# A change to a kernel

A Trainium2 kernel in raw Bass. Each change is traced through the code before it is run; then its result is given, and at the end why.

## The inputs

From the reference program:

~~~python
D_MODEL = 1024
BATCH = 1
SEQ = 128
DEPTH = 2
DEC_BATCH = 1
DEC_SEQ = 256
PAST_LEN = 128
GRID_W = 64
HEAD_DIM = 64
A_HEADS = 4
A_KV = 2
WINDOW = 128
B_HEADS = 4
B_KV = 2
Q_BLOCK = 128
ROPE_THETA = 10000.0
ROPE_QUARTER = HEAD_DIM // 4
SSM_HEADS = 8
SSM_HEAD_DIM = 64
D_SSM = SSM_HEADS * SSM_HEAD_DIM
SSM_GROUPS = 2
SSM_STATE = 64
CONV_W = 3
CHUNK = 128
XBC_DIM = D_SSM + 2 * SSM_GROUPS * SSM_STATE
D_MIX = A_HEADS * HEAD_DIM + B_HEADS * HEAD_DIM + D_SSM
IN_SIZES = (A_HEADS * HEAD_DIM, A_KV * HEAD_DIM, A_KV * HEAD_DIM,
            B_HEADS * HEAD_DIM, B_KV * HEAD_DIM, B_KV * HEAD_DIM,
            D_SSM, XBC_DIM, 2 * SSM_HEADS)
D_IN = (A_HEADS + 2 * A_KV + B_HEADS + 2 * B_KV) * HEAD_DIM + D_SSM + XBC_DIM + 2 * SSM_HEADS
N_EGROUPS = 4
EXPERTS_PER_GROUP = 4
N_EXPERTS = N_EGROUPS * EXPERTS_PER_GROUP
TOP_K_IN_GROUP = 2
D_EXPERT = 256
EPS = 1e-6
kernel_name = 'hymba_prefix_diffusion_step'
f32 = jnp.float32
~~~

The reference program's inputs, by name, type and shape:

~~~text
x_prompt: float32 [1, 128, 1024]
x_sample: float32 [1, 256, 1024]
cache_a_k: float32 [1, 2, 128, 2, 64]
cache_a_v: float32 [1, 2, 128, 2, 64]
cache_b_k: float32 [1, 2, 128, 2, 64]
cache_b_v: float32 [1, 2, 128, 2, 64]
state_ssm_fwd: float32 [1, 2, 8, 64, 64]
state_ssm_bwd: float32 [1, 2, 8, 64, 64]
c: float32 [1, 1024]
c_ctx: float32 [1024]
norm1_g: float32 [2, 1024]
norm2_g: float32 [2, 1024]
final_norm_g: float32 [1024]
w_ada: float32 [2, 1024, 6144]
b_ada: float32 [2, 6144]
w_in: float32 [2, 1024, 2320]
a_sink: float32 [2, 4]
q_norm_g: float32 [2, 64]
k_norm_g: float32 [2, 64]
conv_w: float32 [2, 3, 768]
conv_b: float32 [2, 768]
dt_bias: float32 [2, 2, 8]
a_log: float32 [2, 2, 8]
d_skip: float32 [2, 8]
ssm_norm_g: float32 [2, 512]
w_out: float32 [2, 1024, 1024]
w_router_group: float32 [2, 1024, 4]
b_router_group: float32 [2, 4]
w_router_expert: float32 [2, 1024, 16]
b_router_expert: float32 [2, 16]
w_gate: float32 [2, 16, 1024, 256]
w_up: float32 [2, 16, 1024, 256]
w_down: float32 [2, 16, 256, 1024]
~~~

## The kernel

This version passes the check below. Parts that the changes do not touch are left out, as marked.

~~~python
from contextlib import ExitStack
import numpy as np
import concourse.bass as bass
from concourse import mybir
from concourse.alu_op_type import AluOpType as ALU
ACT = mybir.ActivationFunctionType
F32 = mybir.dt.float32
F32R = mybir.dt.float32r
BF16 = mybir.dt.bfloat16
I32 = mybir.dt.int32
AX = mybir.AxisListType
P = 128
DEPTH, D, SEQ, DEC = 2, 1024, 128, 256
KD = D // P
TILES = (SEQ + DEC) // P
TOK = TILES * P
HD = 64
NH, NKV = 4, 2
SH, SG, DS = 8, 2, 512
XBC, DT = 768, 16
DT_PAD = 32
D_IN = 2320
OFF_B, OFF_Z, OFF_XBC, OFF_DT = 512, 1024, 1536, 2304
NG, EPG, FE = 4, 4, 256
NE = NG * EPG
EPS = 1e-6
SCALE = HD ** -0.5
# ... lines 28 to 33 left out
PARTS = 6
# ... lines 35 to 39 left out
N_PROW = 92
T_DTB, T_AL, T_DSK, T_SINK, T_BG, T_BE, T_GQK = 0, 16, 32, 40, 44, 48, 64
N_TAB = T_GQK + 6 * HD
# ... lines 43 to 45 left out
R_PICK = R_EIGHT + DT
N_PCOL = R_PICK + 2 * (NG + NE)
AT_TAB = 0
AT_WR = AT_TAB + DEPTH * N_TAB
# ... lines 50 to 65 left out
    key = np.arange(DEC)[None, :]
# ... lines 67 to 90 left out
def parameters(i):
    t = np.zeros((P, N_PARAMS), np.float32)
    tab = t[:, AT_TAB:AT_WR].reshape(P, DEPTH, N_TAB)
# ... lines 94 to 98 left out
        for name, at in (("dt_bias", T_DTB), ("a_log", T_AL), ("d_skip", T_DSK), ("a_sink", T_SINK),
                         ("b_router_group", T_BG), ("b_router_expert", T_BE)):
# ... lines 101 to 114 left out
BLOCKS = [(m, t) for m in range(TILES) for t in range(2)]
HEADS = [(m, t, kv, i) for m, t in BLOCKS for i in range(2) for kv in range(NKV)]
PAIRS = len(HEADS) // 2
# ... lines 118 to 167 left out
def layer_steps(l):
# ... lines 169 to 182 left out
    at = heads.index(("scores", 2))
    heads[at:at] = [("ssm_off", 1)]
    at = heads.index(("scores", 3))
    heads[at:at] = [("ssm_off", 2)]
    at = heads.index(("scale", PAIRS - 1)) + 1
    heads[at:at] = [("wsplit", 0)]
    at = heads.index(("scores", 2))
# ... lines 190 to 209 left out
    at = experts.index(("combine",))
    experts[at:at] = ahead[4:]
    if ahead:
        at = experts.index(("weights", 0))
        experts[at:at] = [("ada_turn", l + 1, 0)]
    if l + 1 in ROUNDED:
        at = experts.index(("turn_hid", 0, NE - 1))
# ... lines 217 to 219 left out
def build(nc, a, a_out):
# ... lines 221 to 263 left out
        return key[0] in ("w_hi", "h_hi")
# ... lines 265 to 269 left out
    for n, key in enumerate(pieces):
        if key in late:
# ... lines 272 to 279 left out
        if key in held_by:
# ... lines 281 to 283 left out
        elif key in [("ada", x, 1, k) for x in ROUNDED for k in (2, 3)]:
# ... lines 285 to 294 left out
        for n, key in enumerate(more_pieces):
            key = (key[0], l, *key[1:])
            place[key], in_slot[key] = more_slots[n % len(more_slots)], n // len(more_slots) + 1
    with ExitStack() as ctx:
        def sb(name, shape, dt=F32, c=ctx):
            return c.enter_context(nc.sbuf_tensor(name, shape, dt))[:]
# ... lines 301 to 307 left out
                n[0] += 1
                return n[0]
            return more
        xT = sb("xT", [P, KD, TOK])
# ... lines 312 to 317 stand in the diff
            hT_lo = sb("hT_lo", [P, KD, TOK], F32R, c=shared)
            ring_r = sb("ring_r", [P, RING, PIECE], F32R, c=shared)
        with ExitStack() as shared:
            sb("ring_front", [P, KD * TOK + H_AT * PIECE], c=shared)
            hT_hi = sb("hT_hi", [P, KD, TOK], F32R, c=shared)
# ... lines 323 to 328 left out
        tab = par[:, AT_TAB:AT_WR].rearrange("p (l n) -> p l n", l=DEPTH)
# ... lines 330 to 337 left out
        amul = sb("amul", [P, DEPTH, 2, KD, 2])
        eps_col = sb("eps_col", [P, 1])
        sides = sb("sides", [P, 2, P], F32R)
        ones = sb("ones", [P, P])
# ... lines 342 to 348 stand in the diff
        def c_(name, n=P):
            return const[:, C_AT[name]:C_AT[name] + n]
        mix = ExitStack()
        with mix:
            row = sb("row", [P, TILES, 1024], c=mix)
            with ExitStack() as after_gate:
                m_hi = sb("m_hi", [P, 4, TOK], F32R, c=after_gate)
            z = sb("z", [P, TILES, DS], c=mix)
            with ExitStack() as after_scan:
                o_lo = sb("o_lo", [P, 4, TOK], F32R, c=after_scan)
            xbc = sb("xbc", [P, 6, TOK], c=mix)
            with ExitStack() as after_scores:
                o_hi = sb("o_hi", [P, 4, TOK], F32R, c=after_scores)
            with ExitStack() as ahead_of_qk:
                w_hi0 = sb("w_hi0", [P, PIECE], F32R, c=ahead_of_qk)
            qkT = sb("qkT", [P, 6, TOK], c=mix)
            with ExitStack() as ahead_of_state:
# ... lines 366 to 373 left out
            dtd = sb("dtd", [P, TILES, SH], c=mix)
            skip = sb("skip", [P, TILES, SH], c=mix)
            cbd = sb("cbd", [P, 32], c=mix)[:, 0:2]
            with ExitStack() as shared_late:
                pT = sb("pT", [P, 2, NKV, 3, 2, P], c=shared_late)
                oT = sb("oT", [P, 4, TOK], c=shared_late)
            with ExitStack() as ahead_of_masks:
                h_f = sb("h_f", [P, KD, TOK], c=ahead_of_masks)
            ud = sb("ud", [P, 2, 2, SH, P], F32R, c=mix)
            da_hi = sb("da_hi", [P, TILES, DT], F32R, c=mix)
            da_lo = sb("da_lo", [P, TILES, DT], c=mix)
            mm = sb("mm", [P, SH, P], c=mix)
            cbw = sb("cbw", [P, SH, P], c=mix)
            hin = sb("hin", [P, 2, 2 * P], c=mix)
            tmp = sb("tmp", [P, 3, DS], c=mix)
            stout = sb("stout", [P, 2, 4, HD], c=mix)
            dts = sb("dts", [P, TILES, DT], c=mix)
# ... lines 391 to 399 stand in the diff
        with moe:
            splits.append(sb("split2", [P, 2, PIECE], F32R, c=moe))
            h_hi = sb("h_hi", [P, TILES, KD, P], F32R, c=moe)
            h_lo = sb("h_lo", [P, TILES, KD, P], F32R, c=moe)
            sel = sb("sel", [P, TILES, NG, P], F32R, c=moe)
            with ExitStack() as ahead_of_gather:
# ... lines 406 to 408 left out
            with ExitStack() as ahead_of_gather:
# ... lines 410 to 444 left out
        const_in, pcol_in, par_in = (sem(n) for n in ("const_in", "pcol_in", "par_in"))
        x_in = [sem(f"x_in{half}") for half in range(2)]
        dve_step, act_step, pool_step = (sem(n) for n in ("dve_step", "act_step", "pool_step"))
# ... lines 448 to 450 left out
        setup_act, setup_dve = sem("setup_act"), sem("setup_dve")
        sig, per = {}, {}
        dve_steps, act_steps, pool_steps = counter(), counter(), counter()
# ... lines 454 to 460 stand in the diff
        more_full = [[sem(f"more{l}_bank{b}_full") for b in range(7)] for l in range(DEPTH)]
        more_read = [[sem(f"more{l}_bank{b}_read") for b in range(8)] for l in range(DEPTH)]
        more_ring = [{b: sem(f"more{l}_ring{b}_full") for b in more_slots} for l in range(DEPTH)]
        more_units = [sem(f"more{l}_units_spent") for l in range(DEPTH)]
        more_sig = [{n: sem(f"more{l}_{n}") for n in ("sel", "sgl", "yhi", "whi", "wlo", "hthi", "sq", "fold")} for l in range(DEPTH)]
# ... lines 466 to 470 left out
        more_fills, more_reads = [[0] * 8 for _ in range(DEPTH)], [[0] * 8 for _ in range(DEPTH)]
        more_units_count = [counter() for _ in range(DEPTH)]
# ... lines 473 to 478 left out
        def fill(key, b=None):
# ... lines 480 to 492 left out
        def bank(key):
            return psum[:, uses[key][0], :]
        def filled(key):
            return full_sem(key), 1
        def full(key):
            return full_sem(key), uses[key][1]
        def was_read(key):
            return read_sem(key), 1
# ... lines 501 to 523 left out
        def in_hi(l, name):
            return sig["in_hi"], per["in_hi"] * l + IN_HI[l][name]
        def in_lo(l, name):
# ... lines 527 to 556 left out
        def _(pe):
            ident = c_("ident")
            def ada(l, t, k):
# ... lines 560 to 568 left out
                if k == KD - 1:
                    last.then_inc(*filled(key))
# ... lines 571 to 573 left out
            def ada_turn(l, t):
# ... lines 575 to 578 left out
                last.then_inc(*filled(("adaT", l, t)))
            def keep(key, n, b):
                pe.wait_ge(*fill(key, b))
                for i in range(n):
                    last = pe.matmul(bank(key), ident_b, mask_b.rearrange("p b k -> p (b k)"), start=True, stop=True,
                                     skip_group_check=True)
                    if i == n - 2:
                        last.then_inc(*filled(key))
                last.then_inc(*was_read(key))
            def sums(l, n):
# ... lines 589 to 596 left out
                last.then_inc(*filled(key))
# ... lines 598 to 600 left out
            def first(j):
# ... lines 602 to 609 left out
                last.then_inc(*filled(key))
                used_with(key, key)
            def first_turn(j):
# ... lines 613 to 615 left out
                for i in range(2):
                    last = pe.matmul(psum[:, 7, 2 * i:2 * i + 2], ada_rows[:, i * P:(i + 1) * P], pcol[:, R_QUADS:R_QUADS + 2],
                                     start=True, stop=True, skip_group_check=True)
                last.then_inc(*filled(key))
# ... lines 620 to 622 left out
            def dt_rows(l):
                pe.wait_ge(*taken(("dtT", l)))
                pe.wait_ge(*fill(("dt", l), uses["dtT", l][0]))
                dst = bank(("dt", l))[:, TOK:TOK + TILES * DT]
                for m in range(TILES):
# ... lines 628 to 633 stand in the diff
                pe.wait_ge(sig["shift_wr"], per["shift_wr"] * l + 1)
                pe.wait_ge(*fill(key, 5))
                dst = bank(key)
                pe.matmul(dst[:, 0:n], ones, shift_sum.rearrange("p j n -> p (j n)"), start=True, stop=True, skip_group_check=True)
                for j in range(2):
                    last = pe.transpose(dst[0:96, (1 + j) * P:(2 + j) * P], shift_in[:, j, :].bitcast(F32), ident)
                last.then_inc(*filled(key))
            def router(l, c):
# ... lines 642 to 646 left out
                pe.matmul(dst[:, 0:TOK], wr_x[:, c, :, :].rearrange("p b n -> p (b n)"), x_hi[:, c % 2, :], start=(c == 0),
                          stop=(c == KD - 1), skip_group_check=True)
                last = pe.matmul(dst[0:64, 0:TOK], wr_x[:, c, 0:2, :].rearrange("p b n -> p (b n)"), x_lo[:, c % 2, :], start=False,
                                 stop=(c == KD - 1), skip_group_check=True)
                last.then_inc(*(filled(key) if c == KD - 1 else (sig["routed"], 1)))
            def moe(l, kind, arg):
                if kind == "weights":
# ... lines 654 to 663 left out
                    last.then_inc(*filled(("cwT", l, p)))
                    for g in range(NG):
# ... lines 666 to 669 left out
                        last.then_inc(*filled(("selT", l, p, g)))
# ... lines 671 to 676 left out
                    last.then_inc(*filled(("cwg", l, p)))
                elif kind == "gather":
# ... lines 679 to 681 left out
                    for n in range(KD * arg[1], KD * (arg[1] + 1)):
# ... lines 683 to 697 left out
                        last.then_inc(*filled(("xg", l, p, t, i)))
# ... lines 699 to 771 left out
            for l in range(DEPTH):
                for step in STEPS[l]:
# ... lines 774 to 782 left out
                    elif kind == "xbc":
# ... lines 784 to 786 left out
                        for i in range(KD // 2):
# ... lines 788 to 792 left out
                            for kk in range(2):
# ... lines 794 to 807 left out
                                if k % 4 == 3:
                                    for q in range(4):
                                        at = k - 3 + q
# ... lines 811 to 879 left out
                    elif kind == "turn_qk":
# ... lines 881 to 884 left out
                        for t in range(2):
                            pe.wait_ge(*fill(("qkT", l, m, t)))
                            dst = bank(("qkT", l, m, t))
                            for i in range(3):
                                at = t * OFF_B + i * P
                                last = pe.transpose(dst[:, i * P:(i + 1) * P], row[:, m, at:at + P], ident)
                            last.then_inc(*filled(("qkT", l, m, t)))
                    elif kind == "ssm_in":
# ... lines 893 to 903 left out
                        for g in range(2):
# ... lines 905 to 909 left out
                            last.then_inc(*filled(("bg1" if g else "bg", l, m)))
                        if m == 0:
# ... lines 912 to 919 left out
                            last.then_inc(*filled(("cum", l)))
                    elif kind == "seg":
# ... lines 922 to 924 left out
                        for g in range(2):
                            pe.wait_ge(*fill(("seg", l, m, g)))
# ... lines 927 to 932 left out
                            last.then_inc(*filled(("seg", l, m, g)))
                    elif kind == "ssm_y":
                        m = arg[0]
                        for g in range(2):
                            pe.wait_ge(*taken(("seg", l, m, g)))
# ... lines 938 to 945 left out
                        last.then_inc(*filled(("ydiag", l, m)))
# ... lines 947 to 962 left out
                        last.then_inc(*filled(("state", l, m)))
                    elif kind == "ssm_off":
# ... lines 965 to 967 left out
                        for g in range(2):
# ... lines 969 to 974 left out
                                                 src[g * 64:g * 64 + 64, :], start=True, stop=True)
                            last.then_inc(*filled(("yoff", l, m, g)))
                    elif kind == "scores":
# ... lines 978 to 983 stand in the diff
                                    pe.wait_ge(*taken(("qkT", l, mq, tq)))
                        m, t, _, i = HEADS[2 * v]
                        for kv in range(NKV):
                            pe.wait_ge(*fill(("scores", l, 2 * v + kv)))
                        dsts = [bank(("scores", l, 2 * v + kv)) for kv in range(NKV)]
                        half = [slice(kv * 64, kv * 64 + 64) for kv in range(NKV)]
                        keys = slice(0, P) if m == 0 else slice(P, TOK)
                        width = P if m == 0 else DEC
# ... lines 992 to 999 stand in the diff
                                                 ckT[half[kv], l, t, :], start=False, stop=True,
                                                 skip_group_check=True)
                                if t == 1:
                                    last.then_inc(*filled(("scores", l, 2 * v + kv)))
# ... lines 1004 to 1012 stand in the diff
                        for u in (2 * v, 2 * v + 1):
# ... lines 1014 to 1020 stand in the diff
                        m, t = BLOCKS[b]
                        for u in range(4 * b, 4 * b + 4):
                            pe.wait_ge(*taken(("turn", l, u)))
                        pe.wait_ge(*fill(("values", l, b)))
                        dst = bank(("values", l, b))
                        chunks = 1 if m == 0 else 3
                        for c in range(chunks):
                            for kv in range(NKV):
                                at = t * OFF_B + 384 + kv * HD
                                v = row[:, 0 if m == 0 else 1 + c, at:at + HD] if c < 2 else \
                                    cv[:, l, t, kv * HD:(kv + 1) * HD]
                                last = pe.matmul(dst[kv * 64:kv * 64 + 64, 0:2 * P], v,
                                                 pT[:, b % 2, kv, c, :, :].rearrange("p i q -> p (i q)"),
                                                 start=(c == 0), stop=(c == chunks - 1))
                        last.then_inc(*filled(("values", l, b)))
                    elif kind == "turn_mix":
                        pe.wait_ge(sig["yn"], per["yn"] * l + 1)
                        for c in range(4, KD):
                            pe.wait_ge(*fill(("mix", l, c)))
# ... lines 1040 to 1042 left out
                            last.then_inc(*filled(("mix", l, c)))
                    elif kind == "wout":
                        for n, (half, part) in enumerate(OUT_UNITS):
                            pe.wait_ge(sig["mlo"], per["mlo"] * l + n + 1)
                            if half == 0:
                                if part:
                                    for k in range(4, KD):
                                        pe.wait_ge(*taken(("mix", l, k)))
                                else:
                                    pe.wait_ge(sig["olo"], per["olo"] * l + 1)
                            hi, lo = out_parts(n)
                            a_hi, a_lo = (m_hi, m_lo) if part else (o_hi, o_lo)
                            for c in range(4 * half, 4 * half + 4):
# ... lines 1056 to 1064 left out
                                if not part:
                                    last.then_inc(*filled(("wout", l, c)))
# ... lines 1067 to 1084 left out
                    elif kind == "hshift":
# ... lines 1086 to 1088 left out
                        pe.matmul(bank(("hrow", l, m, half)), std_r[0:96, m * P:(m + 1) * P],
                                  blk[0:96, 1 if m else 0, 4 * half:4 * half + 4, :].rearrange("p c n -> p (c n)"), start=False,
                                  stop=True, skip_group_check=True).then_inc(*filled(("hrow", l, m, half)))
# ... lines 1092 to 1099 left out
                    elif kind == "logits":
# ... lines 1101 to 1104 left out
                        for m in range(TILES):
                            at = R_PICK + (n if m else 0)
# ... lines 1107 to 1140 left out
        def _(sp):
# ... lines 1142 to 1144 left out
            def load(key):
                dst = slot(key)
                kind, l, at = key[0], key[1], key[2:]
# ... lines 1148 to 1214 left out
        def _(act):
# ... lines 1216 to 1250 left out
            def masked_rest(m):
                for d, tri in enumerate(("incl_f", "incl_b")):
                    for h in range(SH):
                        ins = act.activation(ud[:, 1, d, h, :], c_(tri), ACT.Copy,
                                             scale=da_lo[:, m, SH * d + h:SH * d + h + 1])
# ... lines 1256 to 1286 left out
            def norm(l, n):
# ... lines 1288 to 1300 left out
                for c in range(KD):
                    act.wait_ge(sig["hx"], per["hx"] * (l - 1) + (1, 2, 3, 3, 4, 4, 4, 4)[c])
                    for j, part in ((0, slice(0, P)), (1, slice(P, TOK))):
                        ins = act.activation(hT_hi[:, c, part], hT[:, c, part], ACT.Identity, scale=amul[:, l, 0, c, j:j + 1],
                                             bias=mods[:, l, SH1 + c, j:j + 1])
# ... lines 1306 to 1363 left out
            for l in range(DEPTH):
                for step in STEPS[l]:
# ... lines 1366 to 1399 left out
                    elif kind == "h_split":
# ... lines 1401 to 1406 left out
                        act.copy(hT_hi[:, part, :], hT[:, part, :]).then_inc(sig["in_hi"], 1)
                    elif kind == "xbc":
                        if l == 0:
                            act.wait_ge(par_in, 16)
                            act.activation(a_exp, tab[:, :, T_AL:T_AL + DT], ACT.Exp).then_inc(setup_act, 1)
                        def middle_tap(c):
# ... lines 1413 to 1416 left out
                            act.activation(xbc[:, c, :], bank(key)[:, 0:TOK], ACT.Identity, scale=cw, bias=cb).then_inc(sig["conv"], 1)
# ... lines 1418 to 1423 left out
                        act.activation(dtw[:, 2, :], dtw[:, 1, :], ACT.Ln, bias=one_col).then_inc(sig["dt_r"], 1)
# ... lines 1425 to 1438 left out
                    elif kind == "rows":
# ... lines 1440 to 1446 left out
                        if g == 2:
                            act.copy(z[:, m, :], src).then_inc(*was_read(key))
                            continue
                        act.copy(row[:, m, g * 512:g * 512 + 256].rearrange("p (b a d) -> p a b d", a=2, b=2),
                                 src[:, 0:256].rearrange("p (a b d) -> p a b d", a=2, b=2))
                        act.copy(row[:, m, g * 512 + 256:(g + 1) * 512], src[:, 256:512]).then_inc(*was_read(key))
                    elif kind == "prep":
                        m = arg[0]
                        act.wait_ge(sig["bss"], per["bss"] * l + m + 1)
                        act.activation(nrm[:, 8:14], nrm[:, 0:6], ACT.Ln, bias=eps_col, scale=1.0 / HD).then_inc(act_step, 1)
                        act.wait_ge(act_step, act_steps())
                        act.activation(nrm[:, 16:22], nrm[:, 8:14], ACT.Exp, scale=-0.5).then_inc(sig["brs"], 1)
                    elif kind == "turn_qk":
                        m = arg[0]
                        for t in range(2):
# ... lines 1462 to 1468 stand in the diff
                        act.wait_ge(*full(key))
                        src = bank(key)
                        if m:
                            act.wait_ge(sig["xd"], per["xd"] * l + m)
                            act.wait_ge(*full(("ydiag", l, m - 1)))
                        act.copy(xs, src).then_inc(*was_read(key))
                        if m:
                            act.wait_ge(*taken(("seg", l, m - 1, 1)))
                        else:
# ... lines 1478 to 1480 left out
                            act.activation(ex.rearrange("p k d m h -> p (k d m h)"), src, ACT.Exp).then_inc(*was_read(key))
                        act.wait_ge(sig["dtd"], per["dtd"] * l + 1)
                        for h in range(SH):
                            ins = act.activation(cbw[:, h, :], c_("incl_f"), ACT.Identity, scale=dtd[:, m, h:h + 1],
                                                 bias=dts[:, m, SH + h:SH + h + 1])
                        ins.then_inc(sig["wb"], 1)
                    elif kind == "seg":
                        m = arg[0]
                        for g in range(2):
                            act.wait_ge(*full(("seg", l, m, g)))
                            src = bank(("seg", l, m, g))
                            act.activation(src, src, ACT.Exp).then_inc(sig["seg"], 1)
                    elif kind == "ssm_y":
                        if arg[0] == 0:
# ... lines 1495 to 1497 left out
                            act.copy(stout.rearrange("p a b n -> p (a b n)"), src).then_inc(*was_read(key))
                    elif kind == "silu_z":
                        for m in range(TILES):
                            act.wait_ge(*taken(("row", l, m, 2)))
                        act.activation(z, z, ACT.Silu).then_inc(sig["zs"], 1)
                        act.preload_act_table_set("natural_log_exp_and_others")
# ... lines 1504 to 1510 stand in the diff
                            act.wait_ge(*full(key))
# ... lines 1512 to 1522 stand in the diff
                            m, _, kv, i = HEADS[u]
                            b, chunks = u // 4, 1 if m == 0 else 3
                            key = ("turn", l, u)
# ... lines 1526 to 1529 left out
                            act.copy(pT[:, b % 2, kv, 0:chunks, i, :],
                                     src[:, 0:chunks * P].rearrange("p (c k) -> p c k", k=P)).then_inc(*was_read(key))
                    elif kind == "gate_norm":
                        act.wait_ge(sig["yz"], per["yz"] * l + 1)
                        for m in range(TILES):
                            ins = act.activation(tmp[:, m, :], y[:, m, :], ACT.Square, accum_out=nrm[:, 24 + m:25 + m])
                        ins.then_inc(act_step, 1)
                        act.wait_ge(act_step, act_steps())
                        act.activation(nrm[:, 27:30], nrm[:, 24:27], ACT.Ln, bias=eps_col, scale=1.0 / DS).then_inc(act_step, 1)
                        act.wait_ge(act_step, act_steps())
                        act.activation(nrm[:, 27:30], nrm[:, 27:30], ACT.Exp, scale=-0.5).then_inc(sig["yrs"], 1)
                    elif kind == "turn_mix":
                        for c in range(4, KD):
# ... lines 1543 to 1546 left out
                            act.activation(m_hi[:, c - 4, :], src[:, 0:TOK], ACT.Copy, scale=g).then_inc(sig["mixhi"], 1)
                    elif kind == "wsplit":
                        if arg[0]:
                            for b in range(len(BLOCKS)):
                                act.wait_ge(*taken(("values", l, b)))
                            act.copy(o_hi, oT).then_inc(sig["ohi"], 1)
# ... lines 1553 to 1557 left out
                    elif kind == "token":
                        key = ("token", l)
                        act.wait_ge(*full(key))
                        act.copy(rtok, bank(key)[:, 0:TILES]).then_inc(*was_read(key))
                    elif kind == "shares":
                        act.wait_ge(sig["top"], per["top"] * l + 1)
                        act.activation(rt[:, 2, :, :], rt[:, 2, :, :], ACT.Exp).then_inc(sig["shares"], 1)
# ... lines 1565 to 1571 left out
                    elif kind == "combine":
                        act.wait_ge(sig["top"], per["top"] * l + 2)
                        act.activation(rt[:, 3, :, 0:1], rt[:, 3, :, 0:1], ACT.Exp).then_inc(sig["shares"], 1)
# ... lines 1575 to 1589 left out
        def _(dve):
            tt, ts, stt = dve.tensor_tensor, dve.tensor_scalar, dve.scalar_tensor_tensor
            dve.memset(eps_col, EPS)
            dve.memset(one_col, 1.0)
            dve.memset(ones, 1.0).then_inc(setup_dve, 1)
# ... lines 1595 to 1597 left out
            ts(small[:, 0:16], small[:, 0:16], 1.0, None, ALU.add).then_inc(dve_step, 1)
# ... lines 1599 to 1603 left out
            def ada(l, t):
# ... lines 1605 to 1607 left out
                bias = pcol[:, l * N_PROW + R_BADA + 16 * t:l * N_PROW + R_BADA + 16 * (t + 1)]
# ... lines 1609 to 1628 left out
            def first(j):
# ... lines 1630 to 1632 left out
                bias = pcol[:, R_BADA:R_BADA + 2 * KD].rearrange("p (i c) -> p c i", i=2)[:, j, :]
                mod = mods[:, 0, 0:2 * KD, :].rearrange("p (i c) j -> p c i j", i=2)[:, j, :, :]
                tt(mod, src, bias.unsqueeze(2).to_broadcast((P, 2, 2)), ALU.add).then_inc(*was_read(key))
# ... lines 1636 to 1639 left out
            def norm(l, n):
# ... lines 1641 to 1643 left out
                else:
                    dve.wait_ge(sig["rstd"], l + 1 - sum(1 for x in ROUNDED if x < l))
# ... lines 1646 to 1655 left out
                def parts_of(c):
# ... lines 1657 to 1663 left out
                    tt(hT_lo[:, c, :], h_f[:, c, :], hT_hi[:, c, :].bitcast(F32), ALU.subtract).then_inc(sig["hx_lo"], 1)
# ... lines 1665 to 1679 left out
                for c0, c1 in ((0, 1), (1, KD)):
# ... lines 1681 to 1687 left out
                    for c in range(c0, c1):
                        first(c)
                        for j, part in ((0, slice(0, P)), (1, slice(P, TOK))):
                            ins = ts(hT[:, c, part], hT[:, c, part], amul[:, l, n, c, j:j + 1],
                                     mods[:, l, SH1 + c, j:j + 1], ALU.mult, ALU.add)
# ... lines 1693 to 1698 left out
            def tables():
                dve.wait_ge(const_in, 16)
                dve.tensor_copy(ident_b, c_("ident"))
                dve.tensor_copy(sides[:, 0, :], c_("after"))
                dve.tensor_copy(sides[:, 1, :], c_("before"))
# ... lines 1704 to 1711 stand in the diff
                tt(lo, slot(("wout", l, n)), hi.bitcast(F32), ALU.subtract).then_inc(sig["mlo"], 1)
            def split_win(l, p):
                dve.wait_ge(*in_hi(l, f"w{p}"))
                tt(win_lo(l, p), slot(("win", l, p)), win_hi(l, p).bitcast(F32), ALU.subtract).then_inc(sig["in_lo"], 1)
            def x_rest_split(l, i):
                dve.wait_ge(*wx("wx_hi", l, i))
                tt(x_lo_of(l, i), x_of(l, i), wx_hi[:, i % 2, :, :].bitcast(F32), ALU.subtract).then_inc(sig["wx_lo"], 1)
            def split_h(l, i, c0, c1):
                dve.wait_ge(*in_hi(l, f"h{i}"))
                tt(hT_lo[:, c0:c1, :], hT[:, c0:c1, :], hT_hi[:, c0:c1, :].bitcast(F32), ALU.subtract).then_inc(sig["in_lo"], 1)
            def residual(key, c, l, gate):
                dve.wait_ge(*full(key))
                src = bank(key)
                for j, part in ((0, slice(0, P)), (1, slice(P, TOK))):
                    ins = stt(xT[:, c, part], src[:, part], mods[:, l, gate + c, j:j + 1], xT[:, c, part],
                              ALU.mult, ALU.add)
# ... lines 1728 to 1730 left out
            def x_rest(l, c):
# ... lines 1732 to 1734 left out
                tt(x_lo[:, c % 2, :], xT[:, c, :], x_hi[:, c % 2, :].bitcast(F32), ALU.subtract).then_inc(sig["rests"], 1)
            def shift_parts(l):
# ... lines 1737 to 1740 left out
                bias = tab[:, l, T_BG:T_BG + n]
# ... lines 1742 to 1763 left out
            def first_of(out, eq, scratch, mi):
                iota4 = c_("iota", 4).unsqueeze(1).to_broadcast((P, TILES, 4))
                stt(scratch, eq, -100.0, iota4, ALU.mult, ALU.add).then_inc(dve_step, 1)
                dve.wait_ge(dve_step, dve_steps())
                dve.tensor_reduce(mi, scratch, AX.X, ALU.min).then_inc(dve_step, 1)
# ... lines 1769 to 1823 left out
            for l in range(DEPTH):
                for step in STEPS[l]:
# ... lines 1826 to 1847 left out
                    elif kind == "xbc":
# ... lines 1849 to 1869 left out
                        bias = tab[:, l, T_DTB:T_DTB + DT].unsqueeze(1).to_broadcast((P, TILES, DT))
# ... lines 1871 to 1928 left out
                    elif kind == "ssm_in":
# ... lines 1930 to 1938 left out
                        for g in range(2):
                            ins = stt(tmp[:, g, 0:P], both[g][:, P:2 * P], 1.0, c_("ident"), ALU.mult, ALU.mult,
                                      accum_out=cbd[:, g:g + 1])
# ... lines 1942 to 1947 left out
                        ins.then_inc(sig["skip"], 1)
                        dve.wait_ge(sig["wb"], per["wb"] * l + m + 1)
# ... lines 1950 to 1955 left out
                    elif kind == "seg":
# ... lines 1957 to 1959 left out
                        for g in range(2):
                            key = ("seg", l, m, g)
                            dve.wait_ge(sig["seg"], per["seg"] * l + 2 * m + g + 1)
                            src = psum[:, uses[key][0], :].rearrange("p (h t) -> p h t", h=4)
                            tt(mm[:, 4 * g:4 * g + 4, :], src, cbw[:, 4 * g:4 * g + 4, :], ALU.mult).then_inc(*was_read(key))
                    elif kind == "ssm_y":
# ... lines 1966 to 1970 left out
                        tt(y[:, m, :], src, yx, ALU.add).then_inc(*was_read(key))
                        if m:
# ... lines 1973 to 1985 left out
                            tt(hin[:, d, :], src[:, 0:256], hin[:, d, :], ALU.add).then_inc(*was_read(key))
                    elif kind == "ssm_off":
# ... lines 1988 to 1997 left out
                        dve.wait_ge(*taken(("yoff", l, m, 1)))
                        ym = y[:, m, :].rearrange("p (g n) -> p g n", g=2)
                        for d in range(2):
                            tt(ym, ym, tmp[:, 0:2, d * 256:(d + 1) * 256], ALU.add).then_inc(dve_step, 1)
# ... lines 2002 to 2040 stand in the diff
                        m, t = BLOCKS[b]
                        key = ("values", l, b)
                        dve.wait_ge(*full(key))
# ... lines 2044 to 2046 left out
                    elif kind == "wsplit":
                        if arg[0]:
                            dve.wait_ge(sig["ohi"], per["ohi"] * l + 1)
                            tt(o_lo, oT, o_hi.bitcast(F32), ALU.subtract).then_inc(sig["olo"], 1)
                        out_lo(l, arg[0])
                    elif kind == "turn_mix":
                        for c in range(4, KD):
                            key = ("mix", l, c)
                            dve.wait_ge(sig["mixhi"], per["mixhi"] * l + c - 3)
                            dve.wait_ge(*full(key))
                            g = pcol[:, l * N_PROW + R_SG + c - 4:l * N_PROW + R_SG + c - 3]
                            stt(m_lo[:, c - 4, :], bank(key)[:, 0:TOK], g, m_hi[:, c - 4, :].bitcast(F32),
                                ALU.mult, ALU.subtract).then_inc(*was_read(key))
                    elif kind == "gate":
                        dve.wait_ge(sig["zs"], per["zs"] * l + 1)
# ... lines 2062 to 2064 left out
                        if m == TILES - 1:
                            ins.then_inc(sig["yz"], 1)
                    elif kind == "gate_scale":
                        dve.wait_ge(sig["yrs"], per["yrs"] * l + 1)
                        for m in range(TILES):
                            ins = ts(y[:, m, :], y[:, m, :], nrm[:, 27 + m:28 + m], None, ALU.mult)
                        ins.then_inc(sig["yn"], 1)
                    elif kind == "wout":
                        dve.wait_ge(sig["olo"], per["olo"] * l + 1)
# ... lines 2074 to 2091 left out
                        dve.tensor_reduce(shift_sum, shift_wr, AX.X, ALU.add).then_inc(sig["shift_wr"], 1)
# ... lines 2093 to 2105 left out
                    elif kind == "raw":
# ... lines 2107 to 2112 left out
                        tt(std_r[64:96, :], std[64:96, :], std_r[64:96, :].bitcast(F32), ALU.subtract).then_inc(sig["rests"], 1)
# ... lines 2114 to 2220 left out
        def _(pool):
# ... lines 2222 to 2286 left out
~~~

## The check

Each version is built for the chip and then run in the instruction-level simulator with its race detector on. The run must end, and the outputs must be finite and agree with the reference within bounds. A version can fail by a data race, a semaphore race, a deadlock, NaN or inf, wrong values, a read of memory that it has not written, or a refusal by the build. The simulator fills memory that was never written with NaN and refuses most reads of bytes that still belong to an earlier tile.

## Change 1, to the kernel above

~~~diff
--- before.py
+++ after.py
@@ -312,6 +312,9 @@
         wx_hi = sb("wx_hi", [P, 2, 2, XBC], F32R)
         rstd = sb("rstd", [P, TOK])
         with ExitStack() as shared:
+            prob_space = sb("prob_space", [P, 16 + KD * TOK], c=shared)
+        sb("prob_front", [P, 16])
+        with ExitStack() as shared:
             hT = sb("hT", [P, KD, TOK], c=shared)
             ring = sb("ring", [P, RING, PIECE], c=shared)
         with ExitStack() as shared:
@@ -342,7 +345,6 @@
         one_col = sb("one_col", [P, 1])
         ident_b = sb("ident_b", [P, P], BF16)
         mask_b = sb("mask_b", [P, 2, DEC], BF16)
-        nsink = sb("nsink", [P, DEPTH, NH])
         a_exp = sb("a_exp", [P, DEPTH, DT])
         small = sb("small", [P, 32])
         flag = sb("flag", [P, 24], I32)[:, 0:DEPTH]
@@ -391,9 +393,11 @@
             dav = sb("dav", [P, TILES, DT], c=mix)
             dtw = sb("dtw", [P, 6, TILES * DT], c=mix)
             ex = sb("ex", [P, 3, 2, TILES, SH], c=mix)
-            att = sb("att", [P, 6, len(HEADS)], c=mix)
+            att = sb("att", [P, 3, len(HEADS)], c=mix)
             nrm = sb("nrm", [P, 32], c=mix)
-            probs = hT
+            def probs(u, a, b):
+                at = 12 + u % 8 * TOK + min(u % 8, 4)
+                return prob_space[:, at + a:at + b]
             yx = sb("yx", [P, DS], c=mix)
             sq = row.rearrange("p m n -> p (m n)").rearrange("p (c t) -> p c t", c=KD)
         moe = ExitStack()
@@ -454,7 +458,7 @@
         for name, n in (
                 ("sq", 2 * KD), ("fold", 2), ("rstd", 1), ("h", KD), ("hx", 4), ("hx_hi", KD), ("hx_lo", KD), ("wx_hi", KD // 2), ("wx_lo", KD // 2), ("wx_spent", 1), ("shift_wr", 1), ("scaled", 2 * KD), ("roots", 2), ("rests", KD + 1), ("routed", KD - 1), ("conv", 6), ("xbc_silu", 6), ("dt_na", 1), ("dt_u", 1),
                 ("dt_r", 1), ("da", 1), ("bss", 3), ("brs", 3), ("prep", 3), ("ud", 3), ("ud_lo", 3), ("da_lo", 1), ("xd", 3), ("yx", 3),
-                ("mhi", 4), ("mlo", 4), ("mixhi", 4), ("ohi", 1), ("olo", 1), ("wb", 3), ("dtd", 1), ("skip", 3), ("seg", 6), ("in_hi", PARTS + 2), ("in_lo", PARTS + 3), ("zs", 1), ("nb", PAIRS), ("es", PAIRS // 2), ("pn", PAIRS), ("yz", 1), ("yrs", 1), ("yn", 1),
+                ("mhi", 4), ("mlo", 4), ("mixhi", 4), ("ohi", 1), ("olo", 1), ("wb", 3), ("dtd", 1), ("skip", 3), ("seg", 6), ("in_hi", PARTS + 2), ("in_lo", PARTS + 3), ("zs", 1), ("nb", PAIRS), ("pn", PAIRS), ("yz", 1), ("yrs", 1), ("yn", 1),
                 ("flag", 1), ("top", 2), ("shares", 2), ("chosen", 2), ("hhi", 6),
                 ("sel", TILES), ("sgl", NE), ("yhi", 2 * NG), ("whi", 3 * NE), ("wlo", 3 * NE), ("hthi", NE)):
             sig[name], per[name] = sem(name), n
@@ -628,6 +632,12 @@
                     last = pe.matmul(dst[:, m * DT:(m + 1) * DT], tmp[:, 0, m * P:(m + 1) * P], pcol[:, R_EIGHT:R_EIGHT + DT],
                                      start=True, stop=True, skip_group_check=True)
                 last.then_inc(*filled(("dt", l)))
+            def sink(l, v, kv):
+                m, _, _, i = HEADS[2 * v]
+                w = P if m == 0 else TOK
+                at = T_SINK + 2 * kv + i
+                return pe.matmul(bank(("scores", l, 2 * v + kv))[:, w:w + 1], ones[0:1, :], tab[0:1, l, at:at + 1], start=False,
+                                 stop=True, skip_group_check=True)
             def shift(l):
                 key = ("shift", l)
                 n = 2 * (NG + NE)
@@ -978,6 +988,7 @@
                         v = arg[0]
                         if v == 0:
                             pe.wait_ge(setup_dve, 2)
+                            pe.wait_ge(par_in, 16)
                         if v in (0, 4):
                             for mq in (0,) if v == 0 else (1, 2):
                                 for tq in range(2):
@@ -992,8 +1003,11 @@
                         for kv in range(NKV):
                             last = pe.matmul(dsts[kv][:, 0:width], qkT[half[kv], 3 * t + i, m * P:(m + 1) * P],
                                              qkT[half[kv], 3 * t + 2, keys], start=True, stop=True)
-                            if m == 0:
+                            if m == 0 and t == 1:
                                 last.then_inc(*filled(("scores", l, 2 * v + kv)))
+                        if m == 0 and t == 0:
+                            for kv in range(NKV):
+                                sink(l, v, kv).then_inc(*filled(("scores", l, 2 * v + kv)))
                         if m:
                             for kv in range(NKV):
                                 last = pe.matmul(dsts[kv][:, DEC:TOK], qkT[half[kv], 3 * t + i, m * P:(m + 1) * P],
@@ -1004,9 +1018,10 @@
                             if t == 0:
                                 other = slice((2 - m) * P, (3 - m) * P)
                                 for kv in range(NKV):
-                                    last = pe.matmul(dsts[kv][:, other], ident_b, mask_b[:, m - 1, other], start=False,
-                                                     stop=True, skip_group_check=True)
-                                    last.then_inc(*filled(("scores", l, 2 * v + kv)))
+                                    pe.matmul(dsts[kv][:, other], ident_b, mask_b[:, m - 1, other], start=False,
+                                              stop=True, skip_group_check=True)
+                                for kv in range(NKV):
+                                    sink(l, v, kv).then_inc(*filled(("scores", l, 2 * v + kv)))
                     elif kind == "turn":
                         v = arg[0]
                         pe.wait_ge(sig["pn"], per["pn"] * l + v + 1)
@@ -1014,7 +1029,7 @@
                             pe.wait_ge(*fill(("turn", l, u)))
                             dst = bank(("turn", l, u))
                             for c in range(1 if HEADS[u][0] == 0 else 3):
-                                last = pe.transpose(dst[:, c * P:(c + 1) * P], probs[:, u % 8, c * P:(c + 1) * P], ident)
+                                last = pe.transpose(dst[:, c * P:(c + 1) * P], probs(u, c * P, (c + 1) * P), ident)
                             last.then_inc(*filled(("turn", l, u)))
                     elif kind == "values":
                         b = arg[0]
@@ -1462,7 +1477,8 @@
                             key = ("qkT", l, m, t)
                             act.wait_ge(*full(key))
                             src = bank(key)[:, 0:3 * P].rearrange("p (c t) -> p c t", c=3)
-                            act.copy(qkT[:, 3 * t:3 * t + 3, m * P:(m + 1) * P], src).then_inc(*was_read(key))
+                            act.activation(qkT[:, 3 * t:3 * t + 2, m * P:(m + 1) * P], src[:, 0:2, :], ACT.Copy, scale=SCALE)
+                            act.copy(qkT[:, 3 * t + 2, m * P:(m + 1) * P], src[:, 2, :]).then_inc(*was_read(key))
                     elif kind == "ssm_in":
                         m = arg[0]
                         key = ("xs", l, m)
@@ -1504,7 +1520,7 @@
                     elif kind == "scores":
                         v = arg[0]
                         m, t = HEADS[2 * v][0:2]
-                        w = P if m == 0 else TOK
+                        w = (P if m == 0 else TOK) + (t == 0)
                         act.wait_ge(sig["nb"], per["nb"] * l + v + 1)
                         for u in (2 * v, 2 * v + 1):
                             key = ("scores", l, u)
@@ -1512,11 +1528,8 @@
                             src = bank(key)
                             if u >= 8:
                                 act.wait_ge(*full(("turn", l, u - 8)))
-                            act.activation(probs[:, u % 8, 0:w], src[:, 0:w], ACT.Exp, bias=att[:, 1, u:u + 1],
-                                           scale=SCALE, accum_out=att[:, 2, u:u + 1]).then_inc(*was_read(key))
-                        if t == 0:
-                            act.activation(att[:, 3, 2 * v:2 * v + 2], att[:, 3, 2 * v:2 * v + 2], ACT.Exp)\
-                                .then_inc(sig["es"], 1)
+                            act.activation(probs(u, 0, w), src[:, 0:w], ACT.Exp, bias=att[:, 0, u:u + 1],
+                                           accum_out=att[:, 1, u:u + 1]).then_inc(*was_read(key))
                     elif kind == "turn":
                         v = arg[0]
                         for u in (2 * v, 2 * v + 1):
@@ -1704,8 +1717,6 @@
                 dve.tensor_copy(mask_b, const[:, C_MASK:C_MASK + 2 * DEC].rearrange("p (b k) -> p b k", b=2))\
                     .then_inc(setup_dve, 1)
                 dve.wait_ge(par_in, 16)
-                ts(nsink, tab[:, :, T_SINK:T_SINK + NH], -1.0, None, ALU.mult).then_inc(dve_step, 1)
-                dve.wait_ge(dve_step, dve_steps())
             def out_lo(l, n):
                 dve.wait_ge(sig["mhi"], per["mhi"] * l + n + 1)
                 hi, lo = splits[out_split(n)][:, 0, :], splits[out_split(n)][:, 1, :]
@@ -2002,39 +2013,24 @@
                             dve.wait_ge(dve_step, dve_steps())
                     elif kind == "scores":
                         v = arg[0]
-                        m, t, _, i = HEADS[2 * v]
-                        two = slice(2 * v, 2 * v + 2)
+                        m, t = HEADS[2 * v][0:2]
+                        w = (P if m == 0 else TOK) + (t == 0)
                         for u in (2 * v, 2 * v + 1):
                             dve.wait_ge(*full(("scores", l, u)))
                             src = bank(("scores", l, u))
-                            ins = dve.tensor_reduce(att[:, 0, u:u + 1], src[:, 0:P if m == 0 else TOK], AX.X, ALU.max,
-                                                    negate=True)
-                        ins.then_inc(dve_step, 1)
-                        dve.wait_ge(dve_step, dve_steps())
-                        if t == 0:
-                            sink = nsink[:, l, :].rearrange("p (v i) -> p i v", i=2)[:, i, :]
-                            stt(att[:, 1, two], att[:, 0, two], SCALE, sink, ALU.mult, ALU.min).then_inc(dve_step, 1)
-                            dve.wait_ge(dve_step, dve_steps())
-                            tt(att[:, 3, two], att[:, 1, two], sink, ALU.subtract).then_inc(sig["nb"], 1)
-                        else:
-                            ts(att[:, 1, two], att[:, 0, two], SCALE, None, ALU.mult).then_inc(sig["nb"], 1)
+                            ins = dve.tensor_reduce(att[:, 0, u:u + 1], src[:, 0:w], AX.X, ALU.max, negate=True)
+                        ins.then_inc(sig["nb"], 1)
                     elif kind == "scale":
                         v = arg[0]
-                        m, t = HEADS[2 * v][0:2]
+                        m = HEADS[2 * v][0]
                         two = slice(2 * v, 2 * v + 2)
                         w = P if m == 0 else TOK
                         for u in (2 * v, 2 * v + 1):
                             dve.wait_ge(*taken(("scores", l, u)))
-                        den = att[:, 2, two]
-                        if t == 0:
-                            dve.wait_ge(sig["es"], per["es"] * l + sum(1 for x in range(v + 1) if HEADS[2 * x][1] == 0))
-                            tt(att[:, 4, two], den, att[:, 3, two], ALU.add).then_inc(dve_step, 1)
-                            dve.wait_ge(dve_step, dve_steps())
-                            den = att[:, 4, two]
-                        dve.reciprocal(att[:, 5, two], den).then_inc(dve_step, 1)
+                        dve.reciprocal(att[:, 2, two], att[:, 1, two]).then_inc(dve_step, 1)
                         dve.wait_ge(dve_step, dve_steps())
                         for u in (2 * v, 2 * v + 1):
-                            ins = ts(probs[:, u % 8, 0:w], probs[:, u % 8, 0:w], att[:, 5, u:u + 1], None, ALU.mult)
+                            ins = ts(probs(u, 0, w), probs(u, 0, w), att[:, 2, u:u + 1], None, ALU.mult)
                         ins.then_inc(sig["pn"], 1)
                     elif kind == "values":
                         b = arg[0]
~~~

### Trace

1. The hunks, in order.
 - Allocation: `prob_space` [P, 16+3072] is opened and closed, `prob_front` [P, 16] takes its head, then `hT` follows.
 - `nsink` goes.
 - `att` shrinks from 6 to 3 rows; `probs` becomes a function over `prob_space`.
 - The `es` semaphore goes.
 - New PE helper `sink`: a K=1 matmul into column `w` of a scores bank.
 - PE scores: a `par_in` wait is added, and `filled` moves to the sink for t=0, both for m=0 and for m=1,2.
 - PE turn reads through `probs(...)`.
 - ACT `turn_qk`: the two q chunks are scaled by SCALE, the k chunk is copied.
 - ACT scores: one column wider when t=0, no scale, bias from `att[:, 0]`, the sum to `att[:, 1]`, and no separate sink Exp.
 - DVE `tables`: the `nsink` step goes.
 - DVE scores: only the reductions remain, with `nb` on the second.
 - DVE scale: the reciprocal is taken straight from `att[:, 1]`.

2. Layout of `prob_space`. `at = 12 + u % 8 * TOK + min(u % 8, 4)`. The starts for slots 0..7 are 12, 397, 782, 1167, 1552, 1936, 2320, 2704. HEADS puts u//4 = block and t = block % 2, so slots 0..3 always hold t=0 (up to 385 columns) and slots 4..7 hold t=1 (up to 384). The ends are 397, 782, 1167, 1552, 1936, 2320, 2704, 3088. No two slots meet, and 3088 = 16 + 8*384 is exactly the tensor.

3. Does `prob_space` reach the live ring? It is released before `prob_front` (16 floats) and `hT` (3072 floats) are taken from the same start, so its last column is the last column of `hT`, and the ring starts after it. `hT_lo` and `ring_front` sit in stacks opened after the permanent `prob_front`, so they share the moved base. `att` shrinks by 288 bytes and the 32 of `nsink` go, while `prob_front` adds 64.

4. Lifetime against `hT`. The old `probs = hT` used the same storage; the slots now lie up to four floats earlier, so slot 1 begins three floats inside `hT` chunk 0. Could a slower reader of an `hT` chunk be hit? ACT's first write waits `nb`, which DVE raises after `full(("scores", l, 0))` and 1. PE matmuls start and complete in program order by the Trainium skill's TensorE page, so PE reads of `hT_lo` issued before the scores are over. DVE's own reads precede its `nb` on a strict FIFO queue. The later rewriting of `hT` is in left-out lines; PE's `turn` reads precede `values` and `wout`, whose results DVE must have. Slot reuse: u=8 (slot 0) waits `full(("turn", l, 0))`; u=23 (slot 7) waits turn 15. The reader and the slot agree.

5. Initialised bytes. ACT writes columns 0..w under `prob_space`; DVE scales 0..128 or 0..384 under the same name; PE transposes one or three chunks of the same width. The sink's own probability column is written and never read. Nothing unwritten is read here.

6. The sink operands. `ones[0:1, :]` is fp32 [1, 128] and `tab[0:1, l, at:at+1]` is fp32 [1, 1], both at partition 0; the output is [128, 1] in PSUM. K=1, M=128, N=1 is a legal fp32 matmul. `at = T_SINK + 2*kv + i`; the old view `(v i) -> i v` selected element 2*kv+i, so the head is the same. The old code used `tab` over all partitions as a per-head constant, which means that row 0 holds the value.

7. Who writes those operands before PE reads? `ones` is set by the memset with the first `setup_dve` increment, and PE waits for 2. `tab` comes with `par`, and the new `pe.wait_ge(par_in, 16)` stands at v=0 ahead of every sink; 16 is the full count that DVE and ACT also await.

8. Written bits. v=0 (m=0, t=0): the scores matmul writes columns 0..127 with `start=True`, which clears the bits of the whole 2 KiB bank over all four quadrants. The sink at column 128 has `start=False`; the bit is clear, so it overwrites and stale data is not added. v=4 (m=1, t=0): columns 0..255 start, 256..383 follow with `start=False`, masks add to columns 128..255, then the sink overwrites column 384. v=8 (m=2) does the same with the mask at 0..127. Column 384 is inside 512. For t=1 no sink is written and `w` carries no extra column in ACT or DVE.

9. Does the sink meet another row tile in the same bank? For m=0 the kv=1 scores use SBUF rows 64..127 and its sink uses row 0, both into one bank. The Trainium skill's PSUM page reports collisions between row tiles of one tiling mode; here one matmul has K=64 and the other K=1, and the page gives no case for that pair. For m=1,2 a K=128 mask stands between. Both writers are on the same engine, with matmuls in program order, and they touch disjoint columns. A small doubt remains for v=0 and v=2 and nothing more.

10. `filled` counts. m=0,t=0: once per kv, by the sink. m=0,t=1: by the scores matmul. m>0,t=1: by the cached-key matmul. m>0,t=0: by the sink only, since the mask's `then_inc` is gone. One increment per bank each time, as before, on the last writer of that bank.

11. The scaling. `src[:, 0:2, :]` holds the q chunks of columns 0..255 and `src[:, 2, :]` the k chunk. Every scores matmul takes its q from `3 * t + i`, i in 0, 1, so both fresh and cached keys see SCALE = 1/8 once, an exact factor. The mask is now eight times stronger than it was after scaling; its value is in a left-out line, but allowed places add 0 and blocked ones only sink further. The increment sits on the second ACT instruction; ACT is strict FIFO, so the first write is finished too.

12. Softmax. The reduction covers `w` columns including the sink, so `att[:, 0]` = -max(scores, sink), the old minimum of the two negatives. Exp with that bias and no scale sums the sink into `att[:, 1]`. The reciprocal equals the old denominator's. Results match up to rounding.

13. Ordering after the removed waits. DVE→ACT: `nb` on the second reduction covers both reads of PSUM and both `att` writes, in FIFO order, before ACT touches either bank. ACT→DVE: `taken(("scores", l, u))` for both u sits on the Exp that also makes the sum. The removed `es` wait guarded only the removed `att[:, 3]`. The reciprocal still has its `dve_step` wait before its scalar operand is used.

14. Counters. The removed `dve_step` increments are `nsink` 1, scores 1 or 2, and scale's add 1; each goes together with its `dve_steps()` wait, so later targets stay aligned. `nb` stays at 12 per layer and `pn` at 12. `es` has no printed user left. No cycle is added: ACT already awaits the same load, in its `xbc` step, before the `qkT` copies that PE's scores wait for.

15. Forecast. No printed line breaks ordering, bits or values. The riskiest new access is the sink column, an accumulate-flag write to a column that no start names; the preceding `start=True` on the same bank closes it. The remaining doubt is the row-tile pair in step 9. The version should pass.

Verdict before the run: it passes the check (chance of passing: 84 in 100).

### Result

The version passed the check. It also gave the right result on a Trainium2 chip.

## Why change 1 passed

A near version failed with a data race:

~~~text
RaceCondition: Single-core race (core 0)
WRITE(ring_r) without proper synchronization with prior op READ(ring) which is PE instruction #120, but this WRITE is only synchronized with PE instructions through #109.
Prior Instruction I-223 :  PE Matmult out=[dt.float32@psum_set+396800:[[4096, 32], [1, 256]]] in=[dt.float32@ring_set+12032:[[16384, 128], [1, 256]], dt.float32@silu_c_set+224:[[256, 128], [1, 32]]] start_tensor_calc=False stop_tensor_calc=True tile_size=(128, 32) tile_position=(0, 96)  update:S[bank7_full]++1
[cut]
~~~

From that version to this one:

~~~diff
--- before.py
+++ after.py
@@ -313,6 +313,8 @@
         rstd = sb("rstd", [P, TOK])
         with ExitStack() as shared:
-            h_space = sb("hT", [P, KD * TOK + 4], c=shared)
-            hT = h_space[:, 0:KD * TOK].rearrange("p (c t) -> p c t", c=KD)
+            prob_space = sb("prob_space", [P, 16 + KD * TOK], c=shared)
+        sb("prob_front", [P, 16])
+        with ExitStack() as shared:
+            hT = sb("hT", [P, KD, TOK], c=shared)
             ring = sb("ring", [P, RING, PIECE], c=shared)
         with ExitStack() as shared:
@@ -395,6 +397,6 @@
             nrm = sb("nrm", [P, 32], c=mix)
             def probs(u, a, b):
-                at = u % 8 * TOK + min(u % 8, 4)
-                return h_space[:, at + a:at + b]
+                at = 12 + u % 8 * TOK + min(u % 8, 4)
+                return prob_space[:, at + a:at + b]
             yx = sb("yx", [P, DS], c=mix)
             sq = row.rearrange("p m n -> p (m n)").rearrange("p (c t) -> p c t", c=KD)
~~~

The easiest place to break is the alignment of three views of one storage: `hT` then `ring`, `hT_lo` then `ring_r`, and `ring_front` then `hT_hi`. Semaphores guard the ring by slot, so slot n must be the same bytes in `ring` and `ring_r`.

The near version made the probability space inside the first view: `h_space` had `KD * TOK + 4` floats. That pushed `ring` at least 4 floats (16 bytes) up, while `ring_r` still followed `KD * TOK` floats. Each `ring_r` slot after the first then covered at least the last 4 floats of the preceding `ring` slot. The message fits: WRITE(ring_r) against PE #120's READ(ring), which starts at 12032 and takes 256 elements, ending at 12288 of a 16384-element row. The overlap of that write with at least the last 4 elements is likely; the message does not print its address.

Here the extra floats come from `sb("prob_front", [P, 16])`, allocated outside the `shared` stacks. All three views start after it, so `ring` and `ring_r` coincide again. `prob_space` spans 16 + 3072 floats and slot 7 ends at 2704 + 384 = 3088, the end of `hT`, so no probability reaches the ring.

The rule, that the aliased views must keep equal offsets, comes from the code; the message shows the breach.

The trace in hindsight. The forecast was right. Step 3 decided it: it places `prob_front` before every `shared` view and ends `prob_space` at the last column of `hT`; step 2's slot numbers recount correctly. Step 15 nevertheless names the sink column, not this alignment, as the riskiest access.

Step 9 is false in "A small doubt remains for v=0 and v=2": v=2 is u=4, block 1, t=1, which issues no sink; the pairs are v=0 and v=1.

The chip's right result settles step 9's row-tile doubt for the runs made; the simulator pass alone would not. Step 11 partly guesses the mask's value, and step 4 leaves the later `hT` rewriting to left-out lines; the pass shows neither did harm in these runs.

To carry over. When a buffer that is one of several views of the same storage is widened, add up the offset of whatever follows it in every view; padding put inside one view only shifts that view's slots against semaphores that count slots.
